# A change to a kernel

A Trainium2 kernel in Tile for eight cores. Each change is traced through the code before it is run; then its result is given, and at the end why.

## The inputs

From the reference program:

~~~python
D_MODEL = 1024
BATCH = 1
SEQ = 512
DEPTH = 1
D_MIX = D_MODEL
HEAD_DIM = 64
RWKV_HEADS = 6
D_RWKV = RWKV_HEADS * HEAD_DIM
DECAY_LORA = 64
AAA_LORA = 64
GATE_LORA = 128
RWKV_LNX_EPS = 64e-5
MOBA_HEADS = 6
D_MOBA = MOBA_HEADS * HEAD_DIM
MOBA_BLOCK = 256
MOBA_TOPK = 3
MOBA_QCHUNK = 32
GMLP_GROUPS = 4
D_GMLP = GMLP_GROUPS * HEAD_DIM
GMLP_CHUNK = 128
D_FF = ((8 * D_MODEL // 3 + 255) // 256) * 256
NORM_EPS = 1e-6
A_COLS = 3 * D_RWKV + DECAY_LORA + AAA_LORA + GATE_LORA
B_COLS = 3 * D_MOBA
C_COLS = 2 * D_GMLP
D_IN = A_COLS + B_COLS + C_COLS
kernel_name = "hymba_rwkv7_moba_gmlp_block"
_first_inputs = setup_float32
_narrow_inputs = setup_float32
~~~

The reference program's inputs, by name, type and shape, before any split over the cores:

~~~text
x: bfloat16 [1, 512, 1024]
pre_mix_g: bfloat16 [1, 1024]
w_in: bfloat16 [1, 1024, 3072]
rwkv_mu: bfloat16 [1, 1408]
rwkv_w0: bfloat16 [1, 384]
rwkv_w2: bfloat16 [1, 64, 384]
rwkv_a0: bfloat16 [1, 384]
rwkv_a2: bfloat16 [1, 64, 384]
rwkv_g2: bfloat16 [1, 128, 384]
rwkv_k_k: bfloat16 [1, 384]
rwkv_k_a: bfloat16 [1, 384]
rwkv_r_k: bfloat16 [1, 6, 64]
rwkv_lnx_g: bfloat16 [1, 384]
rwkv_lnx_b: bfloat16 [1, 384]
gmlp_ln_g: bfloat16 [1, 256]
gmlp_ln_b: bfloat16 [1, 256]
gmlp_w_s: bfloat16 [1, 4, 128, 128]
gmlp_b_s: bfloat16 [1, 4, 128]
w_out: bfloat16 [1, 1024, 1024]
post_mix_g: bfloat16 [1, 1024]
pre_ffn_g: bfloat16 [1, 1024]
w_ffn_in: bfloat16 [1, 1024, 5632]
w_ffn_out: bfloat16 [1, 2816, 1024]
post_ffn_g: bfloat16 [1, 1024]
~~~

## The kernel

This version passes the check below. Parts that the changes do not touch are left out, as marked.

~~~python
import math
from contextlib import ExitStack
import concourse.bass as bass
from concourse import mybir
BF = mybir.dt.bfloat16
F32 = mybir.dt.float32
AF = mybir.ActivationFunctionType
OP = mybir.AluOpType
AX = mybir.AxisListType
ALL = [list(range(8))]
def input_shard_spec():
    return {"w_ffn_out": (None, ("core_a", "core_b", "hbm"), None)}
def kernel(tc, ins, outs):
    nc = tc.nc
    V, S, P, T = nc.vector, nc.scalar, nc.gpsimd, nc.tensor
    with (
        ExitStack() as stack,
        tc.sbuf_pool(name="sb", bufs=1) as sb,
        tc.psum_pool(name="pa", bufs=3) as pa,
        tc.psum_pool(name="pb", bufs=2) as pb,
        tc.psum_pool(name="pd", bufs=1) as pd,
        tc.psum_pool(name="pc", bufs=2) as pc,
    ):
        def bank(pool, shape=None, dt=F32):
            return pool.tile(shape or [128, 512], dt, name="bank")
        def tl(name, shape, dt=BF, tag=None):
            return sb.tile(shape, dt, name=name, tag=tag or name)
        x_in = ins["x"][0]
        w_in = ins["w_in"][0]
        xs = [tl(f"x{i}", [128, 1024]) for i in range(4)]
        gcol = tl("gcol8", [8, 128])
        nc.sync.dma_start(out=xs[0][:], in_=x_in[0:128, :])
        nc.scalar.dma_start(out=xs[1][:], in_=x_in[128:256, :])
        nc.sync.dma_start(out=xs[2][:], in_=x_in[256:384, :])
        nc.scalar.dma_start(out=gcol[:], in_=ins["pre_mix_g"].rearrange("l (k p) -> (l k) p", p=128))
        nc.sync.dma_start(out=xs[3][:], in_=x_in[384:512, :])
        ident = tl("ident", [128, 128])
        V.memset(ident[:], 1.0)
        P.affine_select(out=ident[:], in_=ident[:], pattern=[[-1, 128]], compare_op=OP.is_equal, fill=0.0, base=0, channel_multiplier=1)
        mhalf = tl("mhalf", [128, 4], F32)
        V.memset(mhalf[:], -0.5)
        gpat = tl("gpat", [128, 3], F32)
        V.memset(gpat[:], 0.5)
        V.memset(gpat[:, 1:2], 0.0)
        prm = tl("prm", [32, 128])
        V.memset(prm[:], 0.0)
        pidp = nc.gpsimd.partition_id()
        tri = tl("tri", [128, 2, 128])
        V.memset(tri[:], 1.0)
        low = tl("low", [128, 128])
        V.memset(low[:], 1.0)
        blk8 = tl("blk8", [128, 128])
        V.memset(blk8[:], 1.0)
        cbias = tl("cbias", [128, 128])
        V.memset(cbias[:], 0.0)
        hT = tl("hT", [128, 8, 513])
        V.memset(hT[:, :, 0:1], 0.0)
        ones2 = tl("ones2", [128, 2])
        V.memset(ones2[:], 0.0)
        V.memset(ones2[0:64, 0:1], 1.0)
        V.memset(ones2[64:128, 1:2], 1.0)
        ones64 = tl("ones64", [128, 64])
        V.memset(ones64[:], 1.0)
# ... lines 64 to 69 left out
        L = tl("L", [128, 4, 65], F32)
# ... lines 71 to 77 left out
        def prow(eng, row, ap):
            n = ap.shape[0]
            eng.dma_start(
                out=prm[row : row + n, :].rearrange("p (a c) -> p a c", a=2),
                in_=ap.unsqueeze(1).broadcast_to([n, 2, 64]),
            )
# ... lines 84 to 95 left out
        def wcols(name, segs):
            width = sum(n for _, n in segs)
            t = tl(name, [128, 8, width])
            o = 0
            for start, n in segs:
                nc.sync.dma_start(
                    out=t[:, :, o : o + n],
                    in_=w_in[:, bass.ds(start, n)].rearrange("(k p) c -> p k c", p=128),
                )
                o += n
            return t
        w_k = wcols("w_k", [(384 + hd, 64)])
        w_r = wcols("w_r", [(0 + hd, 64)])
        prow(nc.sync, 9, ins["rwkv_k_a"][:, hs])
        prow(nc.sync, 10, rk_flat[:, hs])
        w_v = wcols("w_v", [(768 + hd, 64), (1408 + 768 + hd, 64)])
        wa2 = tl("wa2", [128, 2, 64])
        for e in range(2):
            nc.sync.dma_start(out=wa2[64 * e : 64 * e + 64, 0, :], in_=ins["rwkv_w2"][0][:, hs])
        for e in range(2):
            nc.sync.dma_start(out=wa2[64 * e : 64 * e + 64, 1, :], in_=ins["rwkv_a2"][0][:, hs])
        w_q = wcols("w_q", [(1408 + hd, 64), (1408 + 384 + hd, 64)])
        nc.sync.dma_start(out=wl[:, :, 128:256], in_=w_in[:, 1280:1408].rearrange("(k p) c -> p k c", p=128))
        g2 = tl("g2", [128, 64])
        nc.sync.dma_start(out=g2[:], in_=ins["rwkv_g2"][0][:, hs])
        lng = tl("lng", [128, 2, 64])
        nc.sync.dma_start(out=lng[:, 0, :], in_=ins["rwkv_lnx_g"][:, hs].broadcast_to([128, 64]))
        nc.sync.dma_start(out=lng[:, 1, :], in_=ins["rwkv_lnx_b"][:, hs].broadcast_to([128, 64]))
        wg = tl("wg", [128, 8, 384])
        gm = nc.sync.snap((pid % 2) * 128)
        for o, start in enumerate([gm + 2560, gm + 2816, 2944 - gm]):
            nc.sync.dma_start(out=wg[:, :, 128 * o : 128 * o + 128], in_=w_in[:, bass.ds(start, 128)].rearrange("(k p) c -> p k c", p=128))
        def rsqrt(name, ss, scale, eps, n=1):
            t = tl(name, [128, n], F32)
            V.tensor_scalar(out=t[:], in0=ss, scalar1=scale, scalar2=eps, op0=OP.mult, op1=OP.add)
            r = tl(name + "r", [128, n], F32)
            P.tensor_tensor(out=r[:], in0=t[:], in1=mhalf[:, 0:n], op=OP.pow)
            return r
        gps = bank(pc, [128, 8], BF)
        T.transpose(gps[:], gcol[:], ident[0:8, 0:8])
        gpre = tl("gpre", [128, 8], F32)
        ssx = tl("ssx", [128, 4, 2], F32)
        sq = tl("sqs", [128, 1, 1024])
        rt = tl("rt", [128, 4], F32)
        ri = tl("ri", [128, 4], F32)
        hps = [[bank(pa), bank(pa), bank(pa), bank(pd)], None]
        def h_tile(i):
            if i == 2:
                hps[1] = [bank(pb), bank(pb), bank(pc), bank(pc)]
            dg = tl(f"dg{i}", [128, 128])
            V.tensor_scalar(out=dg[:], in0=ident[:], scalar1=ri[:, i : i + 1], scalar2=32.0, op0=OP.mult, op1=OP.mult)
            for k in range(8):
                o = 256 * (k % 2) + 128 * (i % 2)
                T.matmul(hps[i // 2][k // 2][:, o : o + 128], xs[i][:, 128 * k : 128 * k + 128], dg[:], start=True, stop=True)
        def h_evac(u):
            for j in range(4):
                src = hps[u][j][:].rearrange("p (k t) -> p k t", k=2)
                dst = hT[:, 2 * j : 2 * j + 2, 1 + 256 * u : 257 + 256 * u]
                if j % 2 == 0:
                    V.tensor_tensor(out=dst, in0=src, in1=gpre[:, 2 * j : 2 * j + 2].unsqueeze(2).broadcast_to([128, 2, 256]), op=OP.mult)
                else:
                    for k in range(2):
                        S.activation(out=dst[:, k], in_=src[:, k], func=AF.Copy, scale=gpre[:, 2 * j + k : 2 * j + k + 1])
        def square(i):
            S.activation(out=sq[:, 0, 0:400], in_=xs[i][:, 0:400], func=AF.Square, accum_out=ssx[:, i, 0:1])
            V.tensor_tensor_reduce(out=sq[:, 0, 400:1024], in0=xs[i][:, 400:1024], in1=xs[i][:, 400:1024], scale=1.0, scalar=0.0, op0=OP.mult, op1=OP.add, accum_out=ssx[:, i, 1:2])
        def rinv(i):
            V.tensor_scalar(out=rt[:, i : i + 1], in0=ssx[:, i, 0:1], scalar1=ssx[:, i, 1:2], scalar2=1024e-6, op0=OP.add, op1=OP.add)
            P.tensor_tensor(out=ri[:, i : i + 1], in0=rt[:, i : i + 1], in1=mhalf[:, 0:1], op=OP.pow)
        mgb = tl("mgb", [128, 2, 2, 64])
        mlow = tl("mlow", [128, 2, 64])
        m8 = tl("m8", [128, 64])
        mn8 = tl("mn8", [128, 64])
        i2 = tl("i2", [128, 64])
        with tc.manual_schedule(engines={mybir.EngineType.DVE, mybir.EngineType.Pool}):
            square(0)
            square(1)
            rinv(0)
            square(2)
            rinv(1)
            h_tile(0)
            square(3)
            rinv(2)
            h_tile(1)
            rinv(3)
# ... lines 181 to 184 left out
            h_evac(1)
            P.affine_select(out=tri[:, 0, :], in_=tri[:, 0, :], pattern=[[1, 128]], compare_op=OP.is_gt, fill=0.0, base=0, channel_multiplier=-1)
            P.affine_select(out=tri[:, 1, :], in_=tri[:, 1, :], pattern=[[1, 128]], compare_op=OP.is_ge, fill=0.0, base=0, channel_multiplier=-1)
            P.affine_select(out=low[:], in_=low[:], pattern=[[-1, 128]], compare_op=OP.is_gt, fill=0.0, base=0, channel_multiplier=1)
            b8v = blk8[:].rearrange("p (b j) -> p b j", j=8)
            P.affine_select(out=b8v, in_=b8v, pattern=[[-8, 16], [0, 8]], compare_op=OP.is_ge, fill=0.0, base=0, channel_multiplier=1)
            P.affine_select(out=b8v, in_=b8v, pattern=[[8, 16], [0, 8]], compare_op=OP.is_ge, fill=0.0, base=7, channel_multiplier=-1)
            P.affine_select(out=cbias[:], in_=cbias[:], pattern=[[-1, 128]], compare_op=OP.is_ge, fill=-1e30, base=0, channel_multiplier=1)
            for p in range(2):
                q = slice(64 * p, 64 * p + 64)
# ... lines 195 to 224 left out
        grow = tl("grow", [4, 3, 256])
        for j, nm in enumerate(["post_mix_g", "pre_ffn_g", "post_ffn_g"]):
            nc.sync.dma_start(out=grow[:, j, :], in_=ins[nm].rearrange("l (q c) -> (l q) c", q=4))
        wf = tl("wf", [128, 8, 2, 352])
# ... lines 229 to 235 left out
        nc.sync.dma_start(out=wd[0:96, 2, :], in_=ins["w_ffn_out"][0][256:352, :])
        pps = bank(pc, [128, 32], BF)
        T.transpose(pps[:], prm[:], ident[0:32, 0:32])
        pcol = tl("pcol", [128, 32], F32)
        V.tensor_copy(out=pcol[:], in_=pps[:])
        V.memset(pcol[64:128, 2:3], 0.0)
        omu = tl("omu", [128, 6], F32)
        V.tensor_scalar(out=omu[:], in0=pcol[:, 0:6], scalar1=-1.0, scalar2=1.0, op0=OP.mult, op1=OP.add)
        half = tl("half", [128, 2], F32)
        V.tensor_scalar(out=half[:], in0=pcol[:, 6:8], scalar1=0.5, scalar2=None, op0=OP.mult)
        hka = tl("hka", [128, 2], F32)
        V.tensor_scalar(out=hka[:, 0:1], in0=pcol[:, 9:10], scalar1=0.5, scalar2=None, op0=OP.mult)
        V.tensor_scalar(out=hka[:, 1:2], in0=pcol[:, 9:10], scalar1=-0.5, scalar2=1.0, op0=OP.mult, op1=OP.add)
        k_k = pcol[:, 8:9]
        r_k = pcol[:, 10:11]
        def split_proj(w, cs, row):
            ps = bank(pa)
            for k in range(8):
                for e in range(2):
                    T.matmul(ps[64 * e : 64 * e + 64, 0:257], w[:, k, cs], hT[:, k, 256 * e : 256 * e + 257], start=(k == 0), stop=(k == 7))
            return ps
        def split_shift(ps, row):
            t = tl(f"sp{row}", [128, 256])
            S.activation(out=t[:], in_=ps[:, 1:257], func=AF.Copy, scale=omu[:, row : row + 1])
            o = tl(f"so{row}", [128, 256])
            V.scalar_tensor_tensor(out=o[:], in0=ps[:, 0:256], scalar=pcol[:, row : row + 1], in1=t[:], op0=OP.mult, op1=OP.add)
            return o
        def full_proj(pool, w, cs):
            ps = bank(pool)
            for k in range(8):
                T.matmul(ps[:], w[:, k, cs], hT[:, k, 1:513], start=(k == 0), stop=(k == 7))
            return ps
        def full_shift(ps, row):
            t = tl(f"fp{row}", [128, 512])
            S.activation(out=t[:], in_=ps[:], func=AF.Copy, scale=omu[:, row : row + 1])
            V.scalar_tensor_tensor(out=t[:, 1:512], in0=ps[:, 0:511], scalar=pcol[:, row : row + 1], in1=t[:, 1:512], op0=OP.mult, op1=OP.add)
            return t
# ... lines 273 to 278 left out
        S.activation(out=thw[:], in_=wdx[:], func=AF.Tanh)
        kx = split_shift(kps, 1)
        sqk = tl("sqk", [128, 256])
        S.activation(out=sqk[:], in_=kx[:], func=AF.Square, scale=k_k)
        rps = split_proj(w_r, c64, 0)
        zps = bank(pc, [128, 256])
        for e in range(2):
            q = slice(64 * e, 64 * e + 64)
            T.matmul(zps[q, :], wa2[q, 0, :], thw[q, :], start=True, stop=True)
        adx = split_shift(adp, 4)
        nps = bank(pc, [128, 4])
        for f in range(2):
            T.matmul(nps[:, 2 * f : 2 * f + 2], sqk[:, 128 * f : 128 * f + 128], ones2[:], start=True, stop=True)
        nmx = tl("nmx", [128, 4], F32)
        V.tensor_scalar(out=nmx[:], in0=nps[:], scalar1=1e-24, scalar2=None, op0=OP.max)
        nri = tl("nri", [128, 4], F32)
        P.tensor_tensor(out=nri[:], in0=nmx[:], in1=mhalf[:], op=OP.pow)
        tz = tl("tz", [128, 256], F32)
        S.activation(out=tz[:], in_=zps[:], func=AF.Tanh, scale=0.5, bias=half[:, 0:1])
        hc = -0.5 * math.exp(-0.5)
        V.tensor_scalar(out=dz[:, :, 1:65], in0=tz[:].rearrange("p (c t) -> p c t", c=4), scalar1=hc, scalar2=hc, op0=OP.mult, op1=OP.add)
        V.tensor_tensor_scan(out=L[:].rearrange("p c t -> p (c t)"), data0=lmask[:].rearrange("p c t -> p (c t)"), data1=dz[:].rearrange("p c t -> p (c t)"), initial=0.0, op0=OP.mult, op1=OP.add)
        vps = full_proj(pa, w_v, slice(0, 128))
        rx = split_shift(rps, 0)
        aps = bank(pc, [128, 256])
        for e in range(2):
            q = slice(64 * e, 64 * e + 64)
            T.matmul(aps[q, :], wa2[q, 1, :], adx[q, :], start=True, stop=True)
        ta = tl("ta", [128, 256])
        S.activation(out=ta[:], in_=aps[:], func=AF.Tanh, scale=0.5, bias=half[:, 1:2])
        eL = tl("eL", [128, 4, 65])
        S.activation(out=eL[:], in_=L[:], func=AF.Exp)
        emL = tl("emL", [128, 4, 64])
        S.activation(out=emL[:], in_=L[:, :, 1:65], func=AF.Exp, scale=-1.0)
        ndg = tl("ndg", [128, 4, 128])
        for c in range(4):
            V.tensor_scalar(out=ndg[:, c, :], in0=ident[:], scalar1=nri[:, c : c + 1], scalar2=None, op0=OP.mult)
        rb = bank(pc, [128, 256])
        for f in range(2):
            for e in range(2):
                T.matmul(rb[:, 128 * f : 128 * f + 128], hsel[:, e, :], ndg[:, 2 * f + e, :], start=(e == 0), stop=(e == 1))
        qps = full_proj(pd, w_q, slice(0, 128))
        f1 = tl("f1", [128, 256])
        V.tensor_scalar(out=f1[:], in0=ta[:], scalar1=hka[:, 0:1], scalar2=hka[:, 1:2], op0=OP.mult, op1=OP.add)
        kp = tl("kp", [128, 256])
        V.tensor_tensor(out=kp[:], in0=kx[:], in1=f1[:], op=OP.mult)
        ab = tl("ab", [128, 256])
        V.tensor_scalar(out=ab[:], in0=ta[:], scalar1=0.5, scalar2=0.5, op0=OP.mult, op1=OP.add)
        kkn = tl("kkn", [128, 256])
        V.scalar_tensor_tensor(out=kkn[:], in0=kx[:], scalar=k_k, in1=rb[:], op0=OP.mult, op1=OP.mult)
        bb = tl("bb", [128, 256])
        V.tensor_tensor(out=bb[:], in0=ab[:], in1=kkn[:], op=OP.mult)
        def v4(t):
            return t[:].rearrange("p (c t) -> p c t", c=4)
        XR = tl("XR", [128, 2, 2, 128])
        BT = tl("BT", [128, 2, 128])
        KT = tl("KT", [128, 2, 128])
        def q4(t):
            return t.rearrange("p h (q t) -> p h q t", q=2)
        def e4(t):
            return t.rearrange("p (h q) t -> p h q t", h=2)
        V.tensor_tensor(out=BT[:].rearrange("p h (q t) -> p (h q) t", q=2), in0=v4(bb), in1=emL[:], op=OP.mult)
        V.scalar_tensor_tensor(out=q4(XR[:, :, 0, :]), in0=e4(v4(kkn)), scalar=-1.0, in1=e4(eL[:, :, 0:64]), op0=OP.mult, op1=OP.mult)
        V.tensor_tensor(out=q4(XR[:, :, 1, :]), in0=e4(v4(rx)), in1=e4(eL[:, :, 1:65]), op=OP.mult)
        rcv = [tl(f"rcv{a}", [128, 8, 32]) for a in range(2)]
        gmr = tl("gmr", [128, 8, 32])
# ... lines 345 to 350 left out
        def send(dst, src, **pat):
            sem = sems.pop()
            cc.remote_dma_broadcast_einops(dst, src, remote_sem=sem, **pat)
            cc.wait_inc(sem, 16, acquire=[dst])
        HP = [slice(0, 64), slice(64, 128)]
        GB = [tl(f"GB{e}", [128, 2, 2, 64]) for e in range(2)]
        GK = [tl(f"GK{e}", [128, 2, 2, 64]) for e in range(2)]
        A = [tl(f"A{e}", [128, 2, 64]) for e in range(2)]
        R = [tl(f"R{e}", [128, 2, 128]) for e in range(2)]
        bktok = tl("bktok", [128, 2, 4, 64])
        vtok = tl("vtok", [128, 4, 129])
        V.memset(vtok[:, :, 128:129], 1.0)
        V.tensor_tensor(out=KT[:].rearrange("p h (q t) -> p (h q) t", q=2), in0=v4(kp), in1=emL[:], op=OP.mult)
        pools = [pa, pb]
        def gram(dst, lt, e):
            ps = bank(pools[e], [128, 2, 2, 64])
            for h in range(2):
                for p in range(2):
                    T.matmul(ps[HP[p], h], lt[HP[e], h, HP[p]], XR[HP[e], h, :, HP[p]], start=True, stop=True)
            V.tensor_tensor(out=dst[e][:], in0=ps[:], in1=mgb[:], op=OP.mult)
        def gram_a(e):
            ps = bank(pools[e], [128, 2, 64])
            for h in range(2):
                for p in range(2):
                    T.matmul(ps[HP[p], h], XR[HP[e], h, 0, HP[p]], BT[HP[e], h, HP[p]], start=True, stop=True)
            V.tensor_tensor(out=A[e][:], in0=ps[:], in1=mlow[:], op=OP.mult)
        def shared_transposes():
            eLC = tl("eLC", [128, 4], F32)
            for e in range(2):
                for p in range(2):
                    S.activation(out=eLC[HP[1 - p], 2 * e : 2 * e + 2], in_=L[HP[e], p::2, 64], func=AF.Exp)
            vx = full_shift(vps, 2)
            vtp = bank(pc, [128, 512], BF)
            for c in range(4):
                T.transpose(vtp[:, 128 * c : 128 * c + 128], vx[:, 128 * c : 128 * c + 128], ident[:])
            S.activation(out=vtok[:, :, 0:128], in_=vtp[:].rearrange("p (c j) -> p c j", c=4), func=AF.Copy)
            tps = bank(pc, [128, 2, 3, 128], BF)
            for f in range(2):
                T.transpose(tps[:, f, 0, :], XR[:, f, 0, :], ident[:])
                T.transpose(tps[:, f, 1, :], BT[:, f, :], ident[:])
                T.transpose(tps[:, f, 2, :], KT[:, f, :], ident[:])
            for e in range(2):
                S.activation(out=R[e][:, :, 64:128], in_=tps[:, :, 0, 64 * e : 64 * e + 64], func=AF.Copy)
            for j in range(2):
                S.activation(
                    out=bktok[:, j].rearrange("p (e h) c -> p h e c", e=2),
                    in_=tps[:, :, 1 + j, :].rearrange("p h (e c) -> p h e c", e=2),
                    func=AF.Copy,
                )
            return eLC
        def keys():
            yield
            gram(GK, KT, 0)
            gram(GK, KT, 1)
            yield
            key_part(0)
            key_part(1)
        def key_part(e):
            r1p = bank(pools[e], [128, 2, 64])
            for h in range(2):
                for p in range(2):
                    T.matmul(r1p[HP[p], h], GK[e][HP[p], h, 0, :], vtok[HP[p], 2 * e + h, 0:64], start=True, stop=True)
            S.activation(out=R[e][:, :, 0:64], in_=r1p[:], func=AF.Copy)
        qk = tl("qk", [64, 2, 512])
        yx = tl("yx", [128, 4, 128])
        def qk_proj():
            S.activation(out=qk[:, 0, :], in_=qps[0:64, :], func=AF.Copy)
            S.activation(out=qk[:, 1, :], in_=qps[64:128, :], func=AF.Copy)
        def moba(a):
            mx = tl(f"mx{a}", [128, 2], F32)
            for j in range(2):
                i = 2 * a + j
                n = 128 * (i + 1)
                ps = bank(pc)
                T.matmul(ps[:, 0:n], qk[:, 0, 128 * i : n], qk[:, 1, 0:n], start=True, stop=False)
                T.matmul(ps[:, 128 * i : n], ident[:], cbias[:], start=False, stop=True)
                V.tensor_reduce(out=mx[:, j : j + 1], in_=ps[:, 0:n], axis=AX.X, op=OP.max)
            nmax = tl(f"nmax{a}", [128, 2])
            V.tensor_scalar(out=nmax[:], in0=mx[:], scalar1=-1.0, scalar2=None, op0=OP.mult)
            yield
            mt = bank(pc, [2, 128], BF)
            T.transpose(mt[:], nmax[:], ident[:])
            nrow = tl(f"nrow{a}", [2, 2, 128])
            V.tensor_tensor(out=nrow[:], in0=mt[:].unsqueeze(1).broadcast_to([2, 2, 128]), in1=ident[0:2, 0:2].unsqueeze(2).broadcast_to([2, 2, 128]), op=OP.mult)
            nflat = nrow[:].rearrange("p i t -> p (i t)")
            yield
            pts = {}
            for u in range(a + 1):
                ps = bank(pc)
                o = 0
                for b in (2 * u, 2 * u + 1):
                    q0 = max(256 * a, 128 * b)
                    n = 256 * a + 256 - q0
                    T.matmul(ps[:, o : o + n], qk[:, 1, 128 * b : 128 * b + 128], qk[:, 0, q0 : q0 + n], start=True, stop=False)
                    T.matmul(ps[:, o : o + n], ones4[0:2, :], nflat[:, q0 - 256 * a : 256], start=False, stop=(u < a))
                    if u == a:
                        T.matmul(ps[:, o : o + 128], cbias[:], ident[:], start=False, stop=True)
                    pts[b] = (u, o - (q0 - 256 * a))
                    o += n
                pt = tl(f"pt{a}{u}", [128, o])
                S.activation(out=pt[:], in_=ps[:, 0:o], func=AF.Exp, scale=0.125)
                for b in (2 * u, 2 * u + 1):
                    pts[b] = (pt, pts[b][1])
                yield
            mo = bank(pc, [128, 2, 65])
            for j in range(2):
                i = 2 * a + j
                for b in range(i + 1):
                    pt, o = pts[b]
                    T.matmul(mo[:, j, :], pt[:, o + 128 * j : o + 128 * j + 128], vtok[:, b, 64:129], start=(b == 0), stop=(b == i))
            rec = tl(f"rec{a}", [128, 2], F32)
            V.reciprocal(out=rec[:], in_=mo[:, :, 64])
            V.tensor_tensor(out=yx[:, 2 * a : 2 * a + 2, 64:128], in0=mo[:, :, 0:64], in1=rec[:].unsqueeze(2).broadcast_to([128, 2, 64]), op=OP.mult)
            yield
        P.affine_select(out=wsp[:], in_=wsp[:], pattern=[[0, 2], [-1, 128]], compare_op=OP.is_ge, fill=0.0, base=0, channel_multiplier=1)
        snd2 = tl("snd2", [128, 8, 32])
        def gmlp():
            wtp = bank(pd, [128, 2, 128], BF)
            for g in range(2):
                T.transpose(wtp[:, g, :], wsp[:, g, :], ident[:])
            wst = tl("wst", [128, 2, 128])
            S.activation(out=wst[:], in_=wtp[:], func=AF.Copy)
            yield
            gp = bank(pd)
            for k in range(8):
                T.matmul(gp[:, 0:256], hq[:, k, :], wg[:, k, 128:384], start=(k == 0), stop=(k == 7))
                if k % 2:
                    yield
            for k in range(8):
                T.matmul(gp[:, 256:384], wg[:, k, 0:128], hq[:, k, :], start=(k == 0), stop=(k == 7))
                if k % 4 == 3:
                    yield
            ps = gp[:, 0:384]
            ga = tl("ga", [128, 384], F32)
            S.activation(out=ga[:], in_=ps, func=AF.Square)
            V.tensor_scalar(out=ga[:], in0=ga[:], scalar1=0.044715, scalar2=1.0, op0=OP.mult, op1=OP.add)
            yield
            V.tensor_tensor(out=ga[:], in0=ps, in1=ga[:], op=OP.mult)
            S.activation(out=ga[:], in_=ga[:], func=AF.Tanh, scale=math.sqrt(2.0 / math.pi))
            yield
            go2 = tl("go2", [128, 384], F32)
            V.scalar_tensor_tensor(out=go2[:], in0=ga[:], scalar=1.0, in1=ps, op0=OP.add, op1=OP.mult)
            bst = tl("bst", [128, 6], F32)
            V.bn_stats(out=bst[:], in_=go2[:, 0:256])
            mv = tl("mv", [128, 2], F32)
            V.bn_aggr(out=mv[:], in_=bst[:])
            gr = rsqrt("gr", mv[:, 1:2], 1.0, 4e-6)
            yield
            gvn = tl("gvn", [128, 128])
            V.tensor_scalar(out=gvn[:], in0=go2[:, 0:128], scalar1=mv[:, 0:1], scalar2=gr[:], op0=OP.subtract, op1=OP.mult)
            V.tensor_tensor(out=gvn[:], in0=gvn[:], in1=gl[:, 0, :], op=OP.mult)
            V.tensor_tensor(out=gvn[:], in0=gvn[:], in1=gl[:, 1, :], op=OP.add)
            yield
            for e in range(2):
                T.matmul(gp[HP[e], 384:512], gvn[:, HP[e]], wst[:, e, :], start=True, stop=True)
            spa = tl("spa", [128, 128], F32)
            V.tensor_tensor(out=spa[:], in0=gp[:, 384:512], in1=bsp[:], op=OP.add)
            for h in range(2):
                V.scalar_tensor_tensor(out=snd2[:, 4 * h : 4 * h + 4, :].rearrange("p r t -> p (r t)"), in0=spa[:], scalar=gsel[:, h : h + 1], in1=go2[:, 256:384], op0=OP.mult, op1=OP.mult)
            yield
        gate = tl("gate", [128, 4, 64])
        G1 = tl("G1", [128, 4, 64])
        G2 = tl("G2", [128, 4, 64])
        def gating():
            ps = bank(pd)
            for k in range(8):
                T.matmul(ps[:], wl[:, k, 128:256], hT[:, k, 1:513], start=(k == 0), stop=(k == 7))
                yield
            l2 = tl("l2", [128, 512])
            l2s = tl("l2s", [128, 512])
            S.activation(out=l2[:], in_=ps[:], func=AF.Copy, scale=omu[:, 5:6])
            S.activation(out=l2s[:, 0:511], in_=ps[:, 0:511], func=AF.Copy, scale=pcol[:, 5:6])
            V.tensor_tensor(out=l2[:, 1:512], in0=l2[:, 1:512], in1=l2s[:, 0:511], op=OP.add)
            tg = tl("tg", [128, 512])
            S.activation(out=tg[:], in_=l2[:], func=AF.Tanh, scale=0.5)
            V.tensor_scalar(out=tg[:], in0=tg[:], scalar1=0.5, scalar2=0.5, op0=OP.mult, op1=OP.add)
            gp = bank(pc, [128, 256])
            for c in range(4):
                T.matmul(gp[:, 64 * c : 64 * c + 64], tg[:, 128 * c : 128 * c + 128], g2[:], start=True, stop=True)
            S.activation(out=gate[:], in_=gp[:].rearrange("p (c i) -> p c i", c=4), func=AF.Copy)
            rkk = tl("rkk", [128, 256])
            P.tensor_tensor(out=rkk[:], in0=rx[:], in1=kp[:], op=OP.mult)
            rk2 = tl("rk2", [128, 2])
            V.tensor_scalar(out=rk2[:], in0=ones2[:], scalar1=r_k, scalar2=None, op0=OP.mult)
            bp = bank(pc, [128, 2, 2])
            for f in range(2):
                T.matmul(bp[:, f, :], rkk[:, 128 * f : 128 * f + 128], rk2[:], start=True, stop=True)
            bon = tl("bon", [128, 4])
            V.tensor_copy(out=bon[:].rearrange("p (e f) -> p f e", e=2), in_=bp[:])
            P.tensor_tensor(out=G1[:], in0=gate[:], in1=lng[:, 0, :].unsqueeze(1).broadcast_to([128, 4, 64]), op=OP.mult)
            P.tensor_tensor(out=G2[:], in0=vtok[:, :, 0:64], in1=bon[:].unsqueeze(2).broadcast_to([128, 4, 64]), op=OP.mult)
            P.tensor_tensor(out=G2[:], in0=G2[:], in1=lng[:, 1, :].unsqueeze(1).broadcast_to([128, 4, 64]), op=OP.add)
            P.tensor_tensor(out=G2[:], in0=G2[:], in1=gate[:], op=OP.mult)
        J32 = tl("J32", [128, 4, 32], F32)
        selq = tl("selq", [4, 4, 32])
        J = J32[:].rearrange("p q t -> p (q t)")
        gains = tl("gains", [128, 3, 256], F32)
        s3 = tl("s3", [128, 2], F32)
        scr = tl("scr", [128, 2, 256])
        x1 = [tl(f"x1{a}", [128, 256], F32) for a in range(2)]
        def tail_constants():
            j32 = tl("j32", [128, 32], F32)
            V.tensor_reduce(out=j32[:], in_=ident[:].rearrange("p (q t) -> p t q", q=4), axis=AX.X, op=OP.add)
            V.tensor_copy(out=J32[:], in_=j32[:].unsqueeze(1).broadcast_to([128, 4, 32]))
            V.tensor_copy(out=selq[:], in_=ident[0:4, 0:4].unsqueeze(2).broadcast_to([4, 4, 32]))
            for a in range(2):
                S.activation(out=scr[:, a, :], in_=xo[:, a, :], func=AF.Square, accum_out=s3[:, a : a + 1])
            for j0, j1 in ((0, 2), (2, 3)):
                yield
                ps = bank(pd)
                n = 256 * (j1 - j0)
                T.matmul(ps[:, 0:n], selq[:].rearrange("p q t -> p (q t)"), grow[:, j0:j1, :].rearrange("p j c -> p (j c)"), start=True, stop=True)
                S.activation(out=gains[:, j0:j1, :].rearrange("p j c -> p (j c)"), in_=ps[:, 0:n], func=AF.Copy)
            yield
        def b2(m):
            return m[:].unsqueeze(1).broadcast_to([128, 2, 64])
        def prod(name, e, l, r, eng, add=None, mask=None, w=64, one=False):
            ps = bank(pools[e], [128, 2, w])
            pe_add = add is not None and eng is S
            for h in range(2):
                for p in range(2):
                    q = HP[p]
                    T.matmul(ps[q, h], l[q, h, :], r[q, h, :], start=True, stop=not pe_add)
                    if pe_add:
                        T.matmul(ps[q, h], ident[q, q], add[q, h, :], start=False, stop=True)
            t = tl(f"{name}{e}", [128, 2, w])
            if one:
                V.tensor_tensor(out=t[:], in0=ps[:], in1=b2(i2), op=OP.add)
            elif mask is not None:
                V.tensor_tensor(out=t[:], in0=ps[:], in1=b2(mask), op=OP.mult)
            elif eng is S:
                S.activation(out=t[:], in_=ps[:], func=AF.Copy)
            elif add is not None:
                V.tensor_tensor(out=t[:], in0=ps[:], in1=add[:], op=OP.add)
            else:
                V.tensor_copy(out=t[:], in_=ps[:])
            return t
        def plus_one(name, e, m):
            t = tl(f"{name}{e}", [128, 2, 64])
            P.tensor_tensor(out=t[:], in0=m[:], in1=b2(i2), op=OP.add)
            return t
        def solve_low(e):
            Ae = A[e][:]
            ATe = GB[e][:, :, 0, :]
            A8 = tl(f"A8{e}", [128, 2, 64])
            A8T = tl(f"A8T{e}", [128, 2, 64])
            V.tensor_tensor(out=A8[:], in0=Ae, in1=b2(m8), op=OP.mult)
            V.tensor_tensor(out=A8T[:], in0=ATe, in1=b2(m8), op=OP.mult)
            A2 = prod("A2", e, A8T, A8, S)
            A2T = prod("A2T", e, A8, A8T, V)
            IA8 = tl(f"IA8{e}", [128, 2, 64])
            IA8T = tl(f"IA8T{e}", [128, 2, 64])
            V.tensor_tensor(out=IA8T[:], in0=A8T[:], in1=b2(i2), op=OP.add)
            V.tensor_tensor(out=IA8[:], in0=A8[:], in1=b2(i2), op=OP.add)
            yield
            W = prod("W", e, IA8T, A2, S, add=IA8)
            A4T = prod("A4T", e, A2, A2T, V)
            WT = prod("WT", e, A2, IA8T, V, add=IA8T)
            yield
            return prod("DT", e, W, A4T, V, add=WT)
        def solve_high(e, DT):
            Ae = A[e][:]
            N1T = prod("N1T", e, Ae, DT, V, mask=mn8)
            v0 = prod("v0", e, DT, R[e], S, w=128)
            yield
            N1 = prod("N1", e, DT, Ae, V, mask=mn8)
            I1T = plus_one("I1T", e, N1T)
            yield
            N2T = prod("N2T", e, N1, N1T, V)
            v1 = prod("v1", e, I1T, v0, S, w=128)
            yield
            I2T = plus_one("I2T", e, N2T)
            N2 = prod("N2", e, N1T, N1, S)
            yield
            I4T = prod("I4T", e, N2, N2T, V, one=True)
            v2 = prod("v2", e, I2T, v1, S, w=128)
            yield
            UQ_[e] = prod("UQ", e, I4T, v2, S, w=128)
        UQ_ = [None, None]
        st = [None]
        RQs = [None, None]
        def states(e):
            U = UQ[e]
            mn = bank(pools[e], [128, 2, 64])
            nn = bank(pools[e], [128, 2, 64])
            for h in range(2):
                tt = 2 * e + h
                for p in range(2):
                    q = HP[p]
                    o = nn[HP[1 - p], h]
                    T.matmul(o, bktok[q, 0, tt, :], U[q, h, 0:64], start=True, stop=False)
                    T.matmul(o, bktok[q, 1, tt, :], vtok[q, tt, 0:64], start=False, stop=True)
                    o = mn[q, h]
                    T.matmul(o, U[q, h, 64:128], bktok[q, 0, tt, :], start=True, stop=True)
            M = tl(f"M{e}", [128, 2, 64])
            V.tensor_tensor(out=M[:], in0=mn[:], in1=b2(i2), op=OP.add)
            D = tl(f"D{e}", [128, 2, 64], F32)
            for h in range(2):
                S.activation(out=D[:, h], in_=nn[:, h], func=AF.Copy, scale=eLC[:, 2 * e + h : 2 * e + h + 1])
            rq = bank(pools[e], [128, 2, 64])
            for h in range(2):
                for p in range(2):
                    q = HP[p]
                    T.matmul(rq[q, h], U[q, h, 64:128], GB[e][q, h, 1, :], start=True, stop=False)
                    T.matmul(rq[q, h], ident[:, HP[e]], XR[:, h, 1, q], start=False, stop=True)
            RQ = tl(f"RQ{e}", [128, 2, 64])
            S.activation(out=RQ[:], in_=rq[:], func=AF.Copy)
            RQs[e] = RQ
            yield
            for h in range(2):
                for p in range(2):
                    c = 4 * e + 2 * h + p
                    if c == 7:
                        break
                    q, qn = HP[p], HP[1 - p]
                    sn = tl(f"st{c + 1}", [128, 64])
                    if c == 0:
                        V.tensor_copy(out=sn[qn], in_=D[qn, h])
                    else:
                        ps = bank(pools[e], [128, 64])
                        T.matmul(ps[qn], M[q, h], st[c][q], start=True, stop=True)
                        V.scalar_tensor_tensor(out=sn[qn], in0=ps[qn], scalar=eLC[qn, 2 * e + h : 2 * e + h + 1], in1=D[qn, h], op0=OP.mult, op1=OP.add)
                    st.append(sn)
                    yield
        snd = [tl(f"snd{a}", [128, 8, 32]) for a in range(2)]
        def outputs(e):
            U, RQ = UQ[e], RQs[e]
            y = bank(pools[e], [128, 2, 64])
            for h in range(2):
                for p in range(2):
                    c, q, o = 4 * e + 2 * h + p, HP[p], y[HP[p], h]
                    T.matmul(o, GB[e][q, h, 1, :], U[q, h, 0:64], start=True, stop=False)
                    T.matmul(o, GK[e][q, h, 1, :], vtok[q, 2 * e + h, 0:64], start=False, stop=(c == 0))
                    if c:
                        T.matmul(o, RQ[q, h], st[c][q], start=False, stop=True)
            bst = tl(f"ybst{e}", [128, 2, 6], F32)
            mv = tl(f"ymv{e}", [128, 2, 2], F32)
            for h in range(2):
                V.bn_stats(out=bst[:, h], in_=y[:, h])
            for h in range(2):
                V.bn_aggr(out=mv[:, h], in_=bst[:, h])
            yr = rsqrt(f"yrs{e}", mv[:, :, 1], 1.0, 64e-5, 2)
            yield
            yc = tl(f"yc{e}", [128, 2, 64])
            for h in range(2):
                V.tensor_scalar(out=yc[:, h], in0=y[:, h], scalar1=mv[:, h, 0:1], scalar2=yr[:, h : h + 1], op0=OP.subtract, op1=OP.mult)
            V.tensor_tensor(out=yc[:], in0=yc[:], in1=G1[:, 2 * e : 2 * e + 2], op=OP.mult)
            V.tensor_tensor(out=yx[:, 2 * e : 2 * e + 2, 0:64], in0=yc[:], in1=G2[:, 2 * e : 2 * e + 2], op=OP.add)
            yield
        def exchange(e):
            yt = bank(pools[e], [128, 2, 128], BF)
            for h in range(2):
                T.transpose(yt[:, h], yx[:, 2 * e + h, :], ident[:])
            V.tensor_copy(out=snd[e][:].rearrange("p r t -> p (r t)"), in_=yt[:].rearrange("p h t -> p (h t)"))
            send(rcv[e][:], snd[e][:], rearrange="R p S f -> S p R f")
        def post(a):
            mix = bank(pools[a], [128, 256])
            slots = [(rcv[a][:, k, :], k) for k in range(6)] + [(gmr[:, 4 * a + j, :], 6 + j % 2) for j in range(4)]
            for j, (lhs, k) in enumerate(slots):
                for q in range(4):
                    T.matmul(mix[32 * q : 32 * q + 32, :], lhs, wo[:, k, 256 * q : 256 * q + 256], start=(j == 0), stop=(j == 9), tile_position=(0, 32 * q))
                if j in (5, 9):
                    yield
            sa = tl(f"sa{a}", [128, 4], F32)
            mg = tl(f"mg{a}", [128, 256], F32)
            V.tensor_tensor(out=mg[:], in0=mix[:], in1=gains[:, 0, :], op=OP.mult)
            S.activation(out=scr[:, a, :], in_=mix[:], func=AF.Square, accum_out=sa[:, 0:1])
            sc2 = tl(f"sc2{a}", [128, 256])
            V.tensor_tensor_reduce(out=sc2[:], in0=mg[:], in1=xo[:, a, :], scale=2.0, scalar=0.0, op0=OP.mult, op1=OP.add, accum_out=sa[:, 1:2])
            S.activation(out=scr[:, a, :], in_=mg[:], func=AF.Square, accum_out=sa[:, 2:3])
            V.tensor_copy(out=sa[:, 3:4], in_=s3[:, a : a + 1])
            yield
            ps = bank(pools[a], [128, 4])
            T.matmul(ps[:], J, sa[:], start=True, stop=True)
            ss = tl(f"ss{a}", [128, 4], F32)
            V.tensor_copy(out=ss[:], in_=ps[:])
            rm = rsqrt(f"rm{a}", ss[:, 0:1], 1.0 / 1024, 1e-6)
            yield
            t1 = tl(f"t1{a}", [128, 1], F32)
            V.scalar_tensor_tensor(out=t1[:], in0=ss[:, 2:3], scalar=rm[:], in1=ss[:, 1:2], op0=OP.mult, op1=OP.add)
            t2 = tl(f"t2{a}", [128, 1], F32)
            V.scalar_tensor_tensor(out=t2[:], in0=t1[:], scalar=rm[:], in1=ss[:, 3:4], op0=OP.mult, op1=OP.add)
            r2 = rsqrt(f"r2{a}", t2[:], 1.0 / 1024, 1e-6)
            yield
            h2 = tl(f"h2{a}", [128, 256])
            V.scalar_tensor_tensor(out=x1[a][:], in0=mg[:], scalar=rm[:], in1=xo[:, a, :], op0=OP.mult, op1=OP.add)
            V.tensor_tensor(out=h2[:], in0=x1[a][:], in1=gains[:, 1, :], op=OP.mult)
            yield
            dg2 = tl(f"dg2{a}", [128, 128])
            V.tensor_scalar(out=dg2[:], in0=ident[:], scalar1=r2[:], scalar2=None, op0=OP.mult)
            hp2 = bank(pools[a], [128, 2, 4, 32])
            for b in range(2):
                T.matmul(hp2[:, b].rearrange("p q t -> p (q t)"), h2[:, 128 * b : 128 * b + 128], dg2[:], start=True, stop=True)
            yield
            hsn = tl(f"hsn{a}", [128, 2, 128])
            for b in range(2):
                src = hp2[:, b].rearrange("p q t -> p (q t)")
                if b:
                    V.tensor_copy(out=hsn[:, b], in_=src)
                else:
                    S.activation(out=hsn[:, b], in_=src, func=AF.Copy)
                send(hall[a][:, b], hsn[:, b], repeat="R p c -> S p R c")
            yield
        ov = outs[0][0].rearrange("(a r t) c -> a t r c", r=8, a=2)
        acts = [None, None]
        obs = [None, None]
        def ffn_in(a):
            act = acts[a] = tl(f"act{a}", [128, 3, 256])
            for m in range(3):
                n = 128 if m < 2 else 96
                ps = bank(pa, [128, 2, 256])
                for e in range(2):
                    for j in range(8):
                        b, q = j // 4, j % 4
                        T.matmul(ps[0:n, e, :], wf[:, 2 * q + b, e, 128 * m : 128 * m + n], hall[a][:, b, :, 32 * q : 32 * q + 32], start=(j == 0), stop=(j == 7))
                    yield
                sg = tl(f"sg{a}{m}", [128, 256])
                S.activation(out=sg[0:n], in_=ps[0:n, 0, :], func=AF.Silu)
                V.tensor_tensor(out=act[0:n, m, :], in0=sg[0:n], in1=ps[0:n, 1, :], op=OP.mult)
                yield
        def ffn_out(a):
            act = acts[a]
            fs = tl(f"fs{a}", [128, 8, 256])
            banks = [bank(pool, [128, 2, 256]) for pool in (pc, pc, pa, pa)]
            for s, ms in ((0, (0, 1)), (0, (2,)), (1, (0, 1, 2))):
                for s2, ps in enumerate(banks):
                    tok = 32 * (2 * s2 + s)
                    for m in ms:
                        n = 128 if m < 2 else 96
                        for q in range(4):
                            T.matmul(ps[32 * q : 32 * q + 32, s, :], act[0:n, m, tok : tok + 32], wd[0:n, m, 256 * q : 256 * q + 256], start=(m == 0), stop=(m == 2), tile_position=(0, 32 * q))
                    if s:
                        if s2 % 2:
                            V.tensor_copy(out=fs[:, 2 * s2 : 2 * s2 + 2, :], in_=ps[:])
                        else:
                            S.activation(out=fs[:, 2 * s2 : 2 * s2 + 2, :], in_=ps[:], func=AF.Copy)
            send(fr[a][0][:], fs[:], rearrange="R p S f -> S p R f")
        def ffn_out_halves(a):
            act = acts[a]
            for hc, pools_ in enumerate(((pc, pc, pa, pa), (pd, pb, pb, pa))):
                fs = tl(f"fs{a}{hc}", [128, 8, 128])
                banks = [bank(pool, [128, 2, 128]) for pool in pools_]
                steps = ((0, (0, 1)), (0, (2,)), (1, (0, 1, 2))) if hc == 0 else ((0, (0, 1, 2)), (1, (0, 1, 2)))
                for s, ms in steps:
                    for s2, ps in enumerate(banks):
                        tok = 32 * (2 * s2 + s)
                        for m in ms:
                            n = 128 if m < 2 else 96
                            for q in range(4):
                                c0 = 256 * q + 128 * hc
                                T.matmul(ps[32 * q : 32 * q + 32, s, :], act[0:n, m, tok : tok + 32], wd[0:n, m, c0 : c0 + 128], start=(m == 0), stop=(m == 2), tile_position=(0, 32 * q))
                        if s:
                            if s2 % 2:
                                V.tensor_copy(out=fs[:, 2 * s2 : 2 * s2 + 2, :], in_=ps[:])
                            else:
                                S.activation(out=fs[:, 2 * s2 : 2 * s2 + 2, :], in_=ps[:], func=AF.Copy)
                send(fr[a][hc][:], fs[:], rearrange="R p S f -> S p R f")
        def final(a):
            fp = bank(pb, [128, 256])
            n = 256 // len(fr[a])
            for h, part in enumerate(fr[a]):
                for r in range(8):
                    T.matmul(fp[:, n * h : n * h + n], ident[:], part[:, r, :], start=(r == 0), stop=(r == 7))
            sf = tl(f"sf{a}", [128, 1], F32)
            S.activation(out=scr[:, a, :], in_=fp[:], func=AF.Square, accum_out=sf[:])
            fg = tl(f"fg{a}", [128, 256], F32)
            V.tensor_tensor(out=fg[:], in0=fp[:], in1=gains[:, 2, :], op=OP.mult)
            yield
            ps = bank(pb, [128, 1])
            T.matmul(ps[:], J, sf[:], start=True, stop=True)
            rf = rsqrt(f"rf{a}", ps[:], 1.0 / 1024, 1e-6)
            ob = tl(f"ob{a}", [128, 256])
            V.scalar_tensor_tensor(out=ob[:], in0=fg[:], scalar=rf[:], in1=x1[a][:], op0=OP.mult, op1=OP.add)
            obs[a] = ob
            yield
        def gather(a):
            for h in range(2):
                p = slice(64 * h, 64 * h + 64)
                send(oall[a][p], obs[a][p], repeat="R p c -> S p R c")
                for q in (2 * h, 2 * h + 1):
                    eng = nc.scalar if a and q % 2 else nc.sync
                    eng.dma_start(out=ov[a, :, :, 256 * q : 256 * q + 256], in_=oall[a][32 * q : 32 * q + 32, :, :])
        def together(*gens):
            live, done = list(enumerate(gens)), {}
            while live:
                for k, g in list(live):
                    try:
                        next(g)
                    except StopIteration as r:
                        done[k] = r.value
                        live.remove((k, g))
            return [done[k] for k in range(len(gens))]
        for e in range(2):
            gram_a(e)
            gram(GB, BT, e)
        wbank = []
        def go(order):
            for name in order.replace(" ", ""):
                if name == "#":
                    if not wbank:
                        wbank.append(bank(pd, [128, 256]))
                    T.matmul(wbank[0][:], ident[:], xs[0][:, 0:256], start=True, stop=True)
                else:
                    next(G[name], None)
        gd = gating()
        G = dict(x=moba(0), m=gmlp(), c=tail_constants())
        def some(name, n):
            for _ in range(n):
                yield next(G[name], None)
        def fill():
            yield from gd
            yield from some("x", 2)
            yield from some("m", 5)
            yield from some("c", 1)
        eLC = shared_transposes()
        DT = together(solve_low(0), solve_low(1), keys())
        qk_proj()
        together(solve_high(0, DT[0]), solve_high(1, DT[1]), fill())
        UQ = UQ_
        E = mybir.EngineType
        stack.enter_context(tc.manual_schedule(engines={E.PE, E.Activation, E.DVE, E.Pool}))
        G.update(s=states(0), t=states(1), o=outputs(0), p=outputs(1), y=moba(1), u=post(0), v=post(1), f=ffn_in(0), g=ffn_in(1), j=final(0), k=final(1))
        go("s s m s m s o m s x m o x m")
        exchange(0)
        go("m t m")
        send(gmr[:], snd2[:], rearrange="R p S f -> S p R f")
        go("c t y c u y u t u y u t p y u u #### u p y u")
        exchange(1)
        S.activation(out=scr[:, 0, 0:1], in_=s3[:, 0:1], func=AF.Silu)
        go("###### f vv v ff f v f v f f v f v f v")
        ffn_out(0)
        go("g g g g g g j g j g g")
        ffn_out_halves(1)
        gather(0)
        go("k k")
        gather(1)
~~~

## The check

Each version is built for the chip and then run in the instruction-level simulator with its race detector on. The run must end, and the outputs must be finite and agree with the reference within bounds. A version can fail by a data race, a semaphore race, a deadlock, NaN or inf, wrong values, a read of memory that it has not written, or a refusal by the build. The simulator fills memory that was never written with NaN and refuses most reads of bytes that still belong to an earlier tile. Tile gives a tile its slot at its first write; tiles of one tag take their slots in the order in which the code first writes them, while other ready work may be reordered; a deadlock over slots is found when the kernel is built.

## Change 1, to the kernel above

~~~diff
--- before.py
+++ after.py
@@ -16,7 +16,8 @@
     with (
         ExitStack() as stack,
         tc.sbuf_pool(name="sb", bufs=1) as sb,
-        tc.psum_pool(name="pa", bufs=3) as pa,
+        tc.psum_pool(name="pa", bufs=2) as pa,
+        tc.psum_pool(name="pw", bufs=1) as pw,
         tc.psum_pool(name="pb", bufs=2) as pb,
         tc.psum_pool(name="pd", bufs=1) as pd,
         tc.psum_pool(name="pc", bufs=2) as pc,
@@ -138,7 +139,7 @@
         sq = tl("sqs", [128, 1, 1024])
         rt = tl("rt", [128, 4], F32)
         ri = tl("ri", [128, 4], F32)
-        hps = [[bank(pa), bank(pa), bank(pa), bank(pd)], None]
+        hps = [[bank(pa), bank(pa), bank(pw), bank(pd)], None]
         def h_tile(i):
             if i == 2:
                 hps[1] = [bank(pb), bank(pb), bank(pc), bank(pc)]
@@ -512,7 +513,7 @@
         G1 = tl("G1", [128, 4, 64])
         G2 = tl("G2", [128, 4, 64])
         def gating():
-            ps = bank(pd)
+            ps = bank(pc)
             for k in range(8):
                 T.matmul(ps[:], wl[:, k, 128:256], hT[:, k, 1:513], start=(k == 0), stop=(k == 7))
                 yield
@@ -520,18 +521,21 @@
             l2s = tl("l2s", [128, 512])
             S.activation(out=l2[:], in_=ps[:], func=AF.Copy, scale=omu[:, 5:6])
             S.activation(out=l2s[:, 0:511], in_=ps[:, 0:511], func=AF.Copy, scale=pcol[:, 5:6])
+            yield
             V.tensor_tensor(out=l2[:, 1:512], in0=l2[:, 1:512], in1=l2s[:, 0:511], op=OP.add)
             tg = tl("tg", [128, 512])
             S.activation(out=tg[:], in_=l2[:], func=AF.Tanh, scale=0.5)
+            rkk = tl("rkk", [128, 256])
+            P.tensor_tensor(out=rkk[:], in0=rx[:], in1=kp[:], op=OP.mult)
+            yield
+            rk2 = tl("rk2", [128, 2])
+            V.tensor_scalar(out=rk2[:], in0=ones2[:], scalar1=r_k, scalar2=None, op0=OP.mult)
             V.tensor_scalar(out=tg[:], in0=tg[:], scalar1=0.5, scalar2=0.5, op0=OP.mult, op1=OP.add)
+            yield
             gp = bank(pc, [128, 256])
             for c in range(4):
                 T.matmul(gp[:, 64 * c : 64 * c + 64], tg[:, 128 * c : 128 * c + 128], g2[:], start=True, stop=True)
             S.activation(out=gate[:], in_=gp[:].rearrange("p (c i) -> p c i", c=4), func=AF.Copy)
-            rkk = tl("rkk", [128, 256])
-            P.tensor_tensor(out=rkk[:], in0=rx[:], in1=kp[:], op=OP.mult)
-            rk2 = tl("rk2", [128, 2])
-            V.tensor_scalar(out=rk2[:], in0=ones2[:], scalar1=r_k, scalar2=None, op0=OP.mult)
             bp = bank(pc, [128, 2, 2])
             for f in range(2):
                 T.matmul(bp[:, f, :], rkk[:, 128 * f : 128 * f + 128], rk2[:], start=True, stop=True)
@@ -541,6 +545,7 @@
             P.tensor_tensor(out=G2[:], in0=vtok[:, :, 0:64], in1=bon[:].unsqueeze(2).broadcast_to([128, 4, 64]), op=OP.mult)
             P.tensor_tensor(out=G2[:], in0=G2[:], in1=lng[:, 1, :].unsqueeze(1).broadcast_to([128, 4, 64]), op=OP.add)
             P.tensor_tensor(out=G2[:], in0=G2[:], in1=gate[:], op=OP.mult)
+            yield
         J32 = tl("J32", [128, 4, 32], F32)
         selq = tl("selq", [4, 4, 32])
         J = J32[:].rearrange("p q t -> p (q t)")
@@ -617,15 +622,17 @@
             I1T = plus_one("I1T", e, N1T)
             yield
             N2T = prod("N2T", e, N1, N1T, V)
+            N2 = prod("N2", e, N1T, N1, V)
+            yield
             v1 = prod("v1", e, I1T, v0, S, w=128)
-            yield
             I2T = plus_one("I2T", e, N2T)
-            N2 = prod("N2", e, N1T, N1, S)
             yield
             I4T = prod("I4T", e, N2, N2T, V, one=True)
+            yield
             v2 = prod("v2", e, I2T, v1, S, w=128)
             yield
             UQ_[e] = prod("UQ", e, I4T, v2, S, w=128)
+            yield
         UQ_ = [None, None]
         st = [None]
         RQs = [None, None]
@@ -787,7 +794,7 @@
             send(fr[a][0][:], fs[:], rearrange="R p S f -> S p R f")
         def ffn_out_halves(a):
             act = acts[a]
-            for hc, pools_ in enumerate(((pc, pc, pa, pa), (pd, pb, pb, pa))):
+            for hc, pools_ in enumerate(((pc, pc, pa, pa), (pd, pb, pb, pw))):
                 fs = tl(f"fs{a}{hc}", [128, 8, 128])
                 banks = [bank(pool, [128, 2, 128]) for pool in pools_]
                 steps = ((0, (0, 1)), (0, (2,)), (1, (0, 1, 2))) if hc == 0 else ((0, (0, 1, 2)), (1, (0, 1, 2)))
@@ -848,29 +855,23 @@
             for name in order.replace(" ", ""):
                 if name == "#":
                     if not wbank:
-                        wbank.append(bank(pd, [128, 256]))
+                        wbank.append(bank(pw, [128, 256]))
                     T.matmul(wbank[0][:], ident[:], xs[0][:, 0:256], start=True, stop=True)
                 else:
                     next(G[name], None)
-        gd = gating()
-        G = dict(x=moba(0), m=gmlp(), c=tail_constants())
+        G = dict(x=moba(0), m=gmlp(), c=tail_constants(), g=gating())
         def some(name, n):
             for _ in range(n):
                 yield next(G[name], None)
-        def fill():
-            yield from gd
-            yield from some("x", 2)
-            yield from some("m", 5)
-            yield from some("c", 1)
         eLC = shared_transposes()
-        DT = together(solve_low(0), solve_low(1), keys())
         qk_proj()
-        together(solve_high(0, DT[0]), solve_high(1, DT[1]), fill())
+        DT = together(solve_low(0), solve_low(1), keys(), some("g", 8))
         UQ = UQ_
         E = mybir.EngineType
         stack.enter_context(tc.manual_schedule(engines={E.PE, E.Activation, E.DVE, E.Pool}))
-        G.update(s=states(0), t=states(1), o=outputs(0), p=outputs(1), y=moba(1), u=post(0), v=post(1), f=ffn_in(0), g=ffn_in(1), j=final(0), k=final(1))
-        go("s s m s m s o m s x m o x m")
+        G.update(a=solve_high(0, DT[0]), b=solve_high(1, DT[1]), s=states(0), t=states(1), o=outputs(0), p=outputs(1), y=moba(1), u=post(0), v=post(1), f=ffn_in(0), h=ffn_in(1), j=final(0), k=final(1))
+        go("a b a b g # a b m a b g m a b g m a b m a b # g")
+        go("s m m s x s m s o m s x x m o x m")
         exchange(0)
         go("m t m")
         send(gmr[:], snd2[:], rearrange="R p S f -> S p R f")
@@ -879,8 +880,8 @@
         S.activation(out=scr[:, 0, 0:1], in_=s3[:, 0:1], func=AF.Silu)
         go("###### f vv v ff f v f v f f v f v f v")
         ffn_out(0)
-        go("g g g g g g j g j g g")
+        go("h h h h j h h j h h h")
+        gather(0)
         ffn_out_halves(1)
-        gather(0)
         go("k k")
         gather(1)
~~~

### Trace

1. The hunks, in order.
 - Pools: `pa` goes from 3 to 2 banks and a new one-bank `pw` appears.
 - `hps[0]`: its third bank moves from `pa` to `pw`.
 - `gating`: its projection bank moves from `pd` to `pc`, yields are added, and `rkk` and `rk2` move up.
 - `solve_high`: `N2` moves to VectorE, `v1` moves later, and there are more yields.
 - `ffn_out_halves`: its last bank becomes `pw`.
 - Driver: the `#` bank moves to `pw`. `fill()` is removed, `g` now names `gating()`, `h` names `ffn_in(1)`, and `a`/`b` name the solves. `qk_proj` is earlier. Three of the `go` strings are new. `gather(0)` precedes `ffn_out_halves(1)`.

2. Bank total: pa 2 + pw 1 + pb 2 + pd 1 + pc 2 = 8. The Trainium skill gives PSUM eight 2 KiB banks per partition, and a 512-column float32 tile is exactly one. The space fits.

3. Does `pa` with two slots block before the manual schedule? `vps` stays open until `full_shift(vps, 2)` in `shared_transposes`. `gram_a(0)` takes the other slot, is evacuated by its `V.tensor_tensor`, and `gram(GB, BT, 0)` follows. No evacuation there needs a later `pa` tile. Lines 273 to 278, which hold the other projections, are left out; the printed `kx`, `adx` and `rx` each read their own bank. No cycle shows.

4. Does `solve_high` finish? Its stages are N1T/v0, N1/I1T, N2T/N2, v1/I2T, I4T, v2, UQ: seven `next` calls. "a b a b g # a b m a b g m a b g m a b m a b # g" holds seven `a` and seven `b`. `UQ_[e]` is set in the seventh, before `s`, and `UQ = UQ_` is the same list. `N2` on VectorE takes the `V.tensor_copy` branch, PSUM to SBUF, which is legal. `v1` reads `I1T` and `v0` from earlier stages.

5. Does `gating` finish? `some("g", 8)` issues the eight matmuls. The four `g` in the first string then run l2/l2s, tanh and `rkk`, `rk2` and `tg`, and finally `gp`, `bp`, `G1` and `G2`. That makes twelve, and the body ends there. `G1` and `G2` are written before `o` reads them. The `pc` projection bank is read out at the ninth call. `gp` and `bp` come at the twelfth, and `moba(0)` starts only in the next string, so two `pc` slots are enough.

6. Do the `moba(0)` and `gmlp` counts hold without `fill()`?
 - `x` needs 4: the second string has x, x x, x, which is 4, before `exchange(0)`.
 - `m` needs 12 (1 + 4 + 2 + 5): the first string gives 4, the second 6, and "m t m" 2, so 12. `snd2` is complete before its send.

7. Does `tail_constants` still run to its end? It has three yields: the `yield` at the head of the loop for (0, 2), the one at the head for (2, 3), and the last.
 - Call 1 writes `J32`, `selq` and `s3`, and stops at the first loop `yield`.
 - Call 2 writes `gains[:, 0:2, :]` and stops at the second loop `yield`.
 - Call 3 writes `gains[:, 2:3, :]`.
 Before the change, `some("c", 1)` in `fill()` gave call 1, and the two `c` in "c t y c u y ..." gave calls 2 and 3.

8. Is the lost call made up elsewhere? Every string of the new version:
 - "a b a b g # ... # g": no c.
 - "s m m s x s m s o m s x x m o x m": no c.
 - "m t m": no c.
 - "c t y c u y u t u y u t p y u u #### u p y u", unchanged: two c.
 - The "######" string, "h h h h j h h j h h h" and "k k": no c.
 `some` is called only with "g". The total is two, so call 3 never happens and its selq matmul and ScalarE copy into `gains[:, 2:3, :]` are never emitted.

9. Who reads those bytes? `final(a)` does `V.tensor_tensor(out=fg[:], in0=fp[:], in1=gains[:, 2, :], op=OP.mult)`. The only printed writer of `gains` is the activation in `tail_constants`, and its only executed trip covers columns 0:2. `gains` is its own tag in `sb` with `bufs=1`, so no earlier tile filled that third. `post` reads `gains[:, 0, :]` and `gains[:, 1, :]`, both written by call 2. So `final(0)`, at the first `j`, multiplies by 256 float32 columns nobody wrote. These hold NaN in the simulator, and `fg` feeds `ob` and the output. No ordering avoids it, since the writer does not exist.

10. Could an earlier deadlock over slots pre-empt this?
 - In `states(0)`, `nn` and `mn` fill both `pa` slots. M and D read them out before `rq` takes one, and `rq` waits on VectorE and ScalarE work that needs nothing later.
 - `y` is open from the first `o` to the second, with one `s` step between, so two `pa` slots suffice.
 - `gp` of gmlp holds `pd` until the twelfth `m`, and `c`'s bank follows it.
 - `ffn_out` takes two `pc` and two `pa` banks after the ninth `f`; `ffn_out_halves` takes its first four after the ninth `h`.
 - `pw` holds `wbank` until the last `#`, and the second half of `ffn_out_halves` comes after that.
 No cycle appears.

11. The moved `gather(0)`: `obs[0]` is set at the second `j`, which precedes it. `send` pops a semaphore per call in a fixed program order; the creation of `sems` is left out. The number of calls is unchanged.

12. Weighing: the banks, the solves, gating, moba and gmlp all close. The one certain fault is the missing third `c`. `gains[:, 2, :]` is read in `final(0)` without ever being written, on every schedule. The NaN in the output is its consequence, so the forecast is a read of unwritten memory, with NaN as the nearest alternative label.

Verdict before the run: it reads memory that it has not written, or goes out of bounds (chance of passing: 3 in 100).

### Result

The version read memory that it had not written, or went out of bounds.

~~~text
concourse.bass_interp.WorkerFailure: Worker process crashed during simulation: 1 (exit code 1), 2 (exit code 1), 3 (exit code 1), 5 (exit code 1), 6 (exit code 1), 7 (exit code 1), 8 (exit code 1)
Worker 1 raised RuntimeError: Attempt to read data for sbuf tensor gains_544 (id: 117) accessed memory that's uninitialized
(The other workers' errors are in this exception's `raised`, and on stderr.)
~~~

## Trying a fix

Steps 8 and 9 found this fault. Worker 1's sbuf tensor gains_544 (id 117) is `gains`, whose columns `gains[:, 2, :]` lack their writer. The repair must supply the third `c` before the first `j`; the string already driving `c` is printed and follows the last `m`.

~~~diff
--- before.py
+++ after.py
@@ -876,5 +876,5 @@
         go("m t m")
         send(gmr[:], snd2[:], rearrange="R p S f -> S p R f")
-        go("c t y c u y u t u y u t p y u u #### u p y u")
+        go("c c t y c u y u t u y u t p y u u #### u p y u")
         exchange(1)
         S.activation(out=scr[:, 0, 0:1], in_=s3[:, 0:1], func=AF.Silu)
~~~

With three `c`, both trips of the loop write all of `gains` before `post` and `final` read it. Both banks come from `pd` after the twelfth `m`, and each is emptied by ScalarE, so no slot cycle appears. Call 1 now writes `selq` just before its matmul, which Tile orders. The remaining risk is a second fault in the rearranged solves, gating or sends that the uninitialized read hid; the printed stage counts all close, so passing is likely. Chance of passing: 88 in 100.

The patched version passed the check.

The pass confirms that the third `c` was the missing piece: `gains[:, 2, :]` is now written before `final(0)` reads it. The patch cures the fault and keeps every hunk of the change. Call 1 now sits in the same string as the other two; by the code, the end of "m t m" would serve as well (not run). The patched version was not run on a chip.

## Why change 1 failed

The rule comes from the check's stated terms: a VectorE read, like this one, of bytes that no instruction has written is refused. Before the change, `yield from some("c", 1)` in `fill()` protected these lines, since it brought the calls of `c` to three.

A chip would be harmed too: by the code, no instruction gives those bytes the post-FFN gain, so the FFN's term in the output would be scaled by whatever SBUF held (not run).

The trace in hindsight. Steps 7 to 9 decided it: three calls needed, two `c` issued, and `final` reading the third slice. Step 12 speaks of NaN in the output; the run stopped at the refused read, before any output was compared.

Step 10 holds in what it says of `y`. In "s m m s x s m s o m s x x m o x m" the one `s` between the two `o` is the fifth; `outputs(0)` allocates `y` from `pools[0]`, and that step takes one other `pa` bank, so two slots suffice.

Step 3 rested partly on left-out lines. The patched version's pass settles the doubts of steps 3, 10 and 11 for the simulator: no slot deadlock, and no race from the moved `gather(0)`.

To carry over. When a change removes a driver that advances a generator, count the remaining `next` calls against the generator's yields, and check that the code after its last needed `yield` is still reached before its results are read.
